# A change to a kernel

A Trainium2 kernel in raw Bass. Each change is traced through the code before it is run; then its result is given, and at the end why.

## The inputs

From the reference program:

~~~python
D_MODEL = 1024
BATCH = 1
SEQ = 256
DEPTH = 1
CHUNK = 64
Q_BLOCK = 128
EPS = 1e-6
D_ATTN = D_MODEL // 2
HEAD_DIM = 64
N_HEADS = D_ATTN // HEAD_DIM
N_IDX_HEADS = 4
IDX_DIM = 64
TOPK_MAX = 256
D_POOL = D_MODEL // 2
POOL_WINDOWS = (2, 4, 8, 16)
N_POOL_GROUPS = len(POOL_WINDOWS)
POOL_GROUP_DIM = D_POOL // N_POOL_GROUPS
N_BRANCH = 2
N_EXPERTS = 32
TOP_K_EXPERTS = 4
D_EXPERT = D_MODEL
SWIGLU_LIMIT = 7.0
SWIGLU_ALPHA = 1.702
_WIDTHS = (D_ATTN, D_ATTN, D_ATTN, N_IDX_HEADS * IDX_DIM, IDX_DIM, N_IDX_HEADS, D_POOL, N_BRANCH * D_MODEL)
D_IN_PROJ = sum(_WIDTHS)
SPLIT_OFFSETS = tuple(int(v) for v in np.cumsum(_WIDTHS)[:-1])
kernel_name = "hybrid_dsa_pool_moe_block"
_drawn_inputs = setup_inputs
def setup_inputs(seed: int = 0) -> dict:
    key = jax.random.key(seed)
    ks = jax.random.split(key, 20)
    f32 = jnp.float32
    nrm = lambda k, shape, s: jax.random.normal(k, shape, f32) * s
    return {
        "x": nrm(ks[0], (BATCH, SEQ, D_MODEL), 1.0),
        "attn_norm_g": 1.0 + nrm(ks[1], (DEPTH, D_MODEL), 0.05),
        "w_in": nrm(ks[2], (DEPTH, D_MODEL, D_IN_PROJ), D_MODEL ** -0.5),
        "q_norm_g": 1.0 + nrm(ks[3], (DEPTH, HEAD_DIM), 0.05),
        "k_norm_g": 1.0 + nrm(ks[4], (DEPTH, HEAD_DIM), 0.05),
        "pool_w": nrm(ks[5], (DEPTH, N_POOL_GROUPS, POOL_GROUP_DIM, POOL_GROUP_DIM), POOL_GROUP_DIM ** -0.5),
        "pool_b": nrm(ks[6], (DEPTH, D_POOL), 0.02),
        "pool_scale": 1.0 + nrm(ks[7], (DEPTH, D_POOL), 0.05),
        "w_branch_attn": nrm(ks[8], (DEPTH, D_ATTN, D_MODEL), D_ATTN ** -0.5),
        "w_branch_pool": nrm(ks[9], (DEPTH, D_POOL, D_MODEL), D_POOL ** -0.5),
        "w_out": nrm(ks[10], (DEPTH, D_MODEL, D_MODEL), D_MODEL ** -0.5),
        "ffn_norm_g": 1.0 + nrm(ks[11], (DEPTH, D_MODEL), 0.05),
        "router_w": nrm(ks[12], (DEPTH, D_MODEL, N_EXPERTS), D_MODEL ** -0.5),
        "router_b": nrm(ks[13], (DEPTH, N_EXPERTS), 0.01),
        "expert_w1": nrm(ks[14], (DEPTH, N_EXPERTS, D_MODEL, 2 * D_EXPERT), D_MODEL ** -0.5),
        "expert_b1": nrm(ks[15], (DEPTH, N_EXPERTS, 2 * D_EXPERT), 0.02),
        "expert_w2": nrm(ks[16], (DEPTH, N_EXPERTS, D_EXPERT, D_MODEL), D_EXPERT ** -0.5),
        "expert_b2": nrm(ks[17], (DEPTH, N_EXPERTS, D_MODEL), 0.02),
    }
def setup_inputs(seed=0):
    import zlib
    import numpy as np
    out = dict(_drawn_inputs(seed))
    spreads = {}
    factors = {'q_norm_g': 4.13, 'k_norm_g': 3.072, 'expert_b1': 5.503, 'expert_b2': 6.362}
    for name, (base, spread) in spreads.items():
        noise = np.random.default_rng([zlib.crc32(name.encode()), seed]).standard_normal(out[name].shape)
        drawn = base * np.exp(spread * noise) if base else spread * noise
        out[name] = __import__('jax').numpy.asarray(drawn.astype(out[name].dtype))
    for name, factor in factors.items():
        out[name] = (out[name] * factor).astype(out[name].dtype)
    return out
~~~

## The kernel

This version passes the check below. Parts that the changes do not touch are left out, as marked.

~~~python
from contextlib import ExitStack
import concourse.bass as bass
from concourse import mybir
F32 = mybir.dt.float32
I32 = mybir.dt.int32
ALU = mybir.AluOpType
ACT = mybir.ActivationFunctionType
AX_X = mybir.AxisListType.X
P = 128
BANK = 512
EPS = 1e-6
CHUNK = 64
# ... lines 13 to 18 left out
INADMISSIBLE = -1.0e38
TAKEN = -3.0e38
SLOTS = 64
FIRST_SLOTS = 64
def block_kernel(nc, x, attn_norm_g, w_in, q_norm_g, k_norm_g, pool_w, pool_b, pool_scale,
                 w_branch_attn, w_branch_pool, w_out, ffn_norm_g, router_w, router_b,
                 expert_w1, expert_b1, expert_w2, expert_b2, out):
    _, T, D = x.shape
    HD = q_norm_g.shape[1]
    DA = w_branch_attn.shape[1]
    H = DA // HD
# ... lines 30 to 33 left out
    TT = T // P
    KD = D // P
    KA = DA // P
    TOPK = min(TOPK_MAX, T // 4)
    KEYS = [P * (tt + 1) for tt in range(TT)]
    KEY_AT = [0, KEYS[0]]
    KEYS_ALL = sum(KEYS)
# ... lines 41 to 54 left out
    CHUNK_N = 4096
# ... lines 56 to 60 left out
    SUMS, GATES, PROBS, HIDDEN = 2, 3, 4, 7
# ... lines 62 to 64 left out
    with ExitStack() as ctx:
# ... lines 66 to 83 left out
        score = scratch(GATES, 2304, KEYS_ALL)
        iwT = score[0:IH, 0:T]
        qT = scratch(GATES, CHUNK_N - KA * T, KA * T).rearrange("p (k t) -> p k t", k=KA)
        probs = [scratch(PROBS, H * KEY_AT[tt], H * KEYS[tt]).rearrange("p (h n) -> p h n", h=H) for tt in range(TT)]
        kT = scratch(PROBS, H * KEYS_ALL, KA * T).rearrange("p (k t) -> p k t", k=KA)
        probsT_early, probsT_late = scratch(PROBS, H * KEYS_ALL, 2 * BANK), scratch(PROBS, 0, 2 * BANK)
# ... lines 90 to 96 stand in the diff
        uT = xn[:, 1, :].rearrange("p (g t) -> p g t", g=G)
        sumT = xn[:, 0, :].rearrange("p (g t) -> p g t", g=G)
        attnT = xn[:, 0, :].rearrange("p (k t) -> p k t", k=KA)
        attnS = xn[:, 1, :].rearrange("p (s k t) -> p s k t", s=4, k=KA // 2)
        pooledS = work[:, 1:3, :].rearrange("p a n -> p (a n)").rearrange("p (s k t) -> p s k t", s=4, k=KA // 2)
        mergedT = xn[:, :, :].rearrange("p a (k t) -> p (a k) t", t=T)
        x1T = work[:, 1:5].rearrange("p a (b t) -> p a b t", b=4)
        hTe, gate_e, sig_e, lin_e, actT_e = (work[:, i] for i in range(5))
        rows_e, out_e, act_e = hTe, lin_e, gate_e
        extra_slot = (work[:, 5:9, :].rearrange("p a n -> p (a n)"), xn[:, :, :].rearrange("p a n -> p (a n)"))
# ... lines 107 to 117 left out
        before = sb("before", [P, P])
# ... lines 119 to 133 left out
        head_ss = sb("head_ss", [P, 2 * TT, H])
# ... lines 135 to 139 left out
        qk_gain = sb("qk_gain", [P, 1])
# ... lines 141 to 150 left out
        bank = [ctx.enter_context(nc.psum_tensor(f"bank{i}", [P, BANK], F32)) for i in range(8)]
# ... lines 152 to 162 left out
        part_in = [sem(f"part_in{i}") for i in range(len(tail_parts))]
        def tail_in(e, c, i):
            return part_in[tail_parts.index((e, c, i))]
# ... lines 166 to 172 stand in the diff
            x1T_ps x1T_act x1T_dve rw_ok groups_ps groups_sb logits2_ps rt_top rt_exp rt_ok weight_ps weight_ok weightT_sb first_pick place_ps
            most_ok result_dve result_act stored bias_ok""".split()
        s = {n: sem(n) for n in names}
# ... lines 176 to 181 left out
        f_w, f_pick, f_ps, f_hT, f_g1, f_gate, f_sig, f_lin, f_half, f_glu, f_actT, f_actTs, f_g2, f_out, f_ids, f_rows, f_rowsT = (
            sem("f_" + n) for n in "w pick ps hT g1 gate sig lin half glu actT actTs g2 out ids rows rowsT".split())
        block = ctx.enter_context(nc.Block())
        class Chain:
            def __init__(self, eng, step):
                self.eng, self.step, self.n = eng, step, 0
            def link(self, ins):
                self.n += 1
                ins.then_inc(self.step, 1)
                self.eng.wait_ge(self.step, self.n)
# ... lines 192 to 197 left out
        def heads(ap):
            return ap.rearrange("p (h d) -> p h d", h=H)
        def inv_rms(tt):
            return stats[:, 0, TT + tt:TT + tt + 1]
# ... lines 202 to 205 left out
        def eps_heads(tt):
            return stats[:, 1, 2 * TT + 2 + tt:2 * TT + 3 + tt]
        def logit_ps(tt, h):
# ... lines 209 to 217 left out
        (KQ, VU, GA, GP, WA, WP) = range(6)
        PIECES = 6
        PIECE_BANKS = ((0, 1, 7), (2, 3, 6), (2, 3, 4), (5, 4, 3), (2, 6, 7), (5, 3, 4))
        def piece_weights(p):
            if p < WA:
                lo, hi = (block_w(i, BANK) for i in ((B_K, B_Q), (B_V, B_U), (B_G0, B_G0 + 1), (B_G0 + 2, B_G0 + 3))[p])
                return lo[:, 0:KD // 2, :], hi[:, 0:KD // 2, :], lo[:, KD // 2:KD, :], hi[:, KD // 2:KD, :]
            return quarters(block_w(B_WA + p - WA, D, KA), KA // 2, BANK)
        def piece_tokens(p):
            a11, a21, a12, a22 = quarters(hT if p < WA else (attnT, pooledT)[p - WA], (KD if p < WA else KA) // 2, P)
            return a11, a12, a21, a22
        def piece_sums(p):
# ... lines 230 to 241 stand in the diff
            if (p, i) in EARLY_SUMS:
                return s["early_sum"], EARLY_SUMS.index((p, i)) + 1
            return s["weight_sum"], WEIGHT_SUMS.index((p, i)) + 1
# ... lines 245 to 248 left out
        def kept(p, n):
            return s["kept_sb"], KEPT.index((p, n)) + 1
# ... lines 251 to 322 left out
        def gather_first(pe, tt, half, blocks=range(4)):
# ... lines 324 to 331 left out
        def transpose_put(pe, dst=ps_out):
# ... lines 333 to 359 left out
        def copy_act_wide(dst, src, blocks=slice(0, 4)):
# ... lines 361 to 545 left out
        def _(pool):
# ... lines 547 to 555 left out
            chain.link(nc.gpsimd.iota(inv_count[:, :, :], [[0, G], [1, 16]], base=1, channel_multiplier=0,
# ... lines 557 to 559 left out
            def early_sum(p, i):
                before_this = EARLY_SUMS.index((p, i))
                if before_this:
# ... lines 563 to 578 stand in the diff
            early_sum(VU, 4)
            pool.wait_ge(s["uT_sb"], 2)
            pool.wait_ge(s["inv_ok"], 1)
            src = uT
            for j in range(G):
                dst = (sumT, diffT)[j % 2]
# ... lines 585 to 587 left out
                chain.link(nc.gpsimd.tensor_tensor(dst[:, j:G, sh:T], src[:, j:G, sh:T], src[:, j:G, 0:T - sh], ALU.add))
                nc.gpsimd.tensor_tensor(diffT[:, j, 0:w], dst[:, j, 0:w], inv_count[:, j, 0:w], ALU.mult).then_inc(pool_step, 1)
                chain.n += 1
                chain.link(nc.gpsimd.tensor_scalar_mul(diffT[:, j, w:T], dst[:, j, w:T], 1.0 / w))
                nc.gpsimd.tensor_tensor(diffT[:, j, :], diffT[:, j, :], uT[:, j, :], ALU.subtract).then_inc(s["diff_ok"], 1)
                src = dst
        @block.scalar
        def _(act):
# ... lines 596 to 599 left out
            for tt in range(TT):
                act.wait_ge(x_in[tt], 16)
                nc.scalar.activation(work[:, 1 + 2 * tt:3 + 2 * tt, :].rearrange("p a n -> p (a n)"), xs[:, tt, :],
                                     ACT.Square, accum_out=stats[:, 0, tt:tt + 1]).then_inc(s["x_ss"], 1)
                act.wait_ge(s["x_ss"], tt + 1)
                nc.scalar.activation(stats[:, 0, TT + tt:TT + tt + 1], stats[:, 0, tt:tt + 1], ACT.Sqrt,
                                     bias=eps[:, 0:1], scale=1.0 / D).then_inc(s["x_rms"], 1)
            act.wait_ge(s["vec_ok"], 2)
            act.wait_ge(s["xT_ps"], 2 * TT)
            for j in range(4):
                k = 4 + j
                nc.scalar.activation(hT[:, k, P:T], bank[2 * TT - 1][:, j * P:(j + 1) * P], ACT.Copy,
                                     scale=vecs[:, V_G1 + k:V_G1 + k + 1]).then_inc(s["hT_act"], 1)
# ... lines 613 to 626 left out
            act.wait_ge(s["idx_ps"], 1)
            iq = bank[4][:, :].rearrange("p (b t) -> p b t", b=2)
            nc.scalar.copy(iqT[:, :, CHUNK:T], iq[:, :, CHUNK:T]).then_inc(s["idx_sb"], 1)
            nc.scalar.copy(iqT[:, :, 0:CHUNK], iq[:, :, CHUNK:2 * CHUNK]).then_inc(s["idx_sb"], 1)
            act.wait_ge(s["idx_ps"], 2)
            nc.scalar.copy(iwT, bank[5][ID:ID + IH, 0:T]).then_inc(s["idx_sb"], 1)
# ... lines 633 to 637 left out
            def keep1(p):
                act.wait_ge(*product_made(p, 1))
                if p:
                    act.wait_ge(s["c11_ok"], p)
                keep(p, kept1, 0, 0).then_inc(s["kept_sb"], 1)
            def keep2(p):
                act.wait_ge(*product_made(p, 6))
                if p:
                    act.wait_ge(s["c12_ok"], p)
                keep(p, kept2, 0, 0).then_inc(s["kept_sb"], 1)
            def keep5(p):
                act.wait_ge(*product_made(p, 5))
# ... lines 650 to 685 stand in the diff
                nc.scalar.copy(kT[:, :, tt * P:(tt + 1) * P], bank[tt][:, :].rearrange("p (k t) -> p k t", k=KA)).then_inc(s["kT_sb"], 1)
            def exponentials(tt):
                act.wait_ge(s["negmax"], tt + 1)
                for h in range(H):
                    nc.scalar.activation(prob(tt, h), prob(tt, h), ACT.Exp, bias=neg_max[:, tt, h:h + 1],
# ... lines 691 to 697 stand in the diff
            exponentials(1)
            def sigmoid(p, tt, half, ready, n):
                act.wait_ge(ready, n)
                dst = gates[:, tt, gate_cols(p, half)]
                src = bank[PIECE_BANKS[p][0]][:, :] if (tt, half) == (1, 0) else dst
                nc.scalar.activation(dst, src, ACT.Sigmoid, scale=inv_rms(tt)).then_inc(s["gate_sb"], 1)
            def probT_out(j):
                act.wait_ge(s["probT_ps"], j + 1)
# ... lines 706 to 713 stand in the diff
            keep2(GA)
            for j in (2, 3):
                probT_out(j)
            sigmoid(GA, 0, 1, s["c12_ok"], GA + 1)
            for j in (4, 5):
                probT_out(j)
            sigmoid(GA, 1, 1, s["c22_ok"], GA + 1)
            sigmoid(GA, 1, 0, *product_made(GA, 4))
            keep1(GP)
# ... lines 723 to 727 left out
            for b in range(2):
                act.wait_ge(s["pooled_ps"], b + 1)
                for g in (2 * b, 2 * b + 1):
                    chain.link(nc.scalar.activation(pooledT[:, g, :], bank[b][:, (g % 2) * T:(g % 2 + 1) * T], ACT.Identity,
                                                    bias=vecs[:, V_PB + g:V_PB + g + 1]))
                    nc.scalar.activation(pooledT[:, g, :], pooledT[:, g, :], ACT.Copy,
                                         scale=vecs[:, V_PS + g:V_PS + g + 1]).then_inc(s["pooled_sb"], 1)
# ... lines 735 to 745 left out
            act.wait_ge(s["c22_ok"], PIECES)
# ... lines 747 to 758 left out
            nc.scalar.activation(rms0, rms0, ACT.Sqrt, bias=part0, scale=1.0 / D).then_inc(s["x1_rms"], 1)
            for b in range(2):
                act.wait_ge(s["x1T_ps"], b + 1)
                nc.scalar.copy(x1T[:, b, :, :], bank[4 + b][:, :].rearrange("p (k t) -> p k t", k=4)).then_inc(s["x1T_act"], 1)
# ... lines 763 to 769 left out
            nc.scalar.copy(x1T[:, 2, :, :], bank[4][:, :].rearrange("p (k t) -> p k t", k=4)).then_inc(s["x1T_act"], 1)
            act.wait_ge(s["x1_ok"], 5)
            square_sum(1, 3 * BANK // 2, BANK // 2, rms1)
            nc.scalar.activation(rms1, rms1, ACT.Sqrt, bias=more1, scale=1.0 / D).then_inc(s["x1_rms"], 1)
            for tt in range(TT):
                act.wait_ge(s["rt_top"], tt + 1)
                nc.scalar.activation(rexp[:, tt, :], logit[:, tt, :], ACT.Exp, bias=rsum[:, tt, 0:1]).then_inc(s["rt_exp"], 1)
            chain.link(nc.scalar.activation(stats[:, 0, 0:1], eps[:, 0:1], ACT.Sigmoid))
            def sigmoid_gate(e):
                act.wait_ge(gate_ok, e + 1)
                nc.scalar.activation(sig_e, gate_e, ACT.Sigmoid, scale=SWIGLU_ALPHA).then_inc(sig_ok, 1)
            def rows_out(e):
                act.wait_ge(gathered, e)
                nc.scalar.copy(rows_e, ps_gather[:, :]).then_inc(rows_ok, 1)
            def actT_out(e, wide):
# ... lines 785 to 787 left out
                else:
                    nc.scalar.copy(actT_e, ps_gate[:, :]).then_inc(actT_sb, 1)
            def putT_out(e):
                act.wait_ge(put_ps, e + 1)
                nc.scalar.copy(putT[:, :], ps_out[:, 0:T]).then_inc(put_sb, 1)
# ... lines 793 to 814 left out
            for h in range(2):
                act.wait_ge(gate_ok, E + h)
                nc.scalar.activation(pairs(sig_e, h), pairs(gate_e, h), ACT.Sigmoid, scale=SWIGLU_ALPHA).then_inc(sig_ok, 1)
            act.wait_ge(put_ps, E)
            nc.scalar.copy(putT_last, ps_gather[:, 0:T]).then_inc(put_sb, 1)
# ... lines 820 to 824 left out
            nc.scalar.copy(out_last, ps_gather[:, :]).then_inc(out_ok, 1)
            act.wait_ge(s["most_ok"], 1)
            most_reg = act.value_load(most_i[0:1, 0:1], min_val=0, max_val=T)
            with act.If(most_reg > FIRST_SLOTS):
                with act.Fori(0, PASSES * E) as n:
                    act.wait_ge(f_ps, n + 1)
                    nc.scalar.copy(putT[:, :], ps_out[:, 0:T])
                    nc.scalar.copy(rows_e, ps_gather[:, :]).then_inc(f_rows, 1)
                    act.wait_ge(f_gate, n + 1)
                    nc.scalar.activation(sig_e, gate_e, ACT.Sigmoid, scale=SWIGLU_ALPHA).then_inc(f_sig, 1)
                    act.wait_ge(f_actT, n + 1)
                    nc.scalar.copy(actT_e, ps_gate[:, :]).then_inc(f_actTs, 1)
                    act.wait_ge(f_g2, n + 1)
                    nc.scalar.copy(out_e, ps_out[:, :]).then_inc(f_out, 1)
                act.wait_ge(acc_done, 2 * TT * (PASSES * E + 1))
            for tt, j in enumerate((1, 2)):
                act.wait_ge(acc_done, j + 1)
                nc.scalar.copy(xs[:, tt, (1 - tt) * BANK:(2 - tt) * BANK], acc[j][:, :]).then_inc(s["result_act"], 1)
# ... lines 843 to 847 left out
        def _(dve):
# ... lines 849 to 854 left out
            def scale_xT(tt, b):
                dve.wait_ge(s["xT_ps"], 2 * tt + b + 1)
                nc.vector.tensor_tensor(hT[:, 4 * b:4 * b + 4, tt * P:(tt + 1) * P], bank[2 * tt + b][:, :].rearrange("p (k t) -> p k t", k=4),
                                        gain[:, 4 * b:4 * b + 4, :], ALU.mult).then_inc(s["hT_dve"], 1)
            def invert_rms(tt):
                dve.wait_ge(s["x_rms"], tt + 1)
                chain.link(nc.vector.reciprocal(inv_rms(tt), inv_rms(tt)))
                nc.vector.tensor_scalar(weight[:, tt, :], ident[:, :], inv_rms(tt), None, ALU.mult).then_inc(s["inv_diag"], 1)
# ... lines 863 to 868 left out
            for tt in range(TT):
                nc.vector.tensor_scalar(inv_dot(tt), inv_rms(tt), ID ** -0.5, None, ALU.mult).then_inc(s["x_inv"], 1)
                nc.vector.tensor_scalar(inv_iw(tt), inv_rms(tt), IH ** -0.5, None, ALU.mult).then_inc(s["x_inv"], 1)
                nc.vector.tensor_scalar(eps_heads(tt), stats[:, 0, tt:tt + 1], EPS / D, EPS * EPS, ALU.mult, ALU.add).then_inc(s["x_inv"], 1)
            def token_sums(p):
# ... lines 874 to 876 left out
                chain.link(nc.vector.tensor_tensor(s2, s1, a11, ALU.subtract))
# ... lines 878 to 881 left out
            token_sums(KQ)
            dve.wait_ge(s["inv_ps"], 1)
            nc.vector.tensor_copy(inv_row, bank[7][:, 0:T]).then_inc(s["inv_row"], 1)
            chain.link(nc.vector.tensor_reduce(mod_e[:, :], ident[:, :].rearrange("p (q e) -> p e q", q=4), AX_X, ALU.add))
# ... lines 886 to 898 stand in the diff
                nc.vector.tensor_tensor(ikT[ID * r:ID * (r + 1), :], bank[5][0:ID, 0:T], inv_row[0:ID, :], ALU.mult).then_inc(s["ik_sb"], 1)
            def weight_sum(p, i):
                before_this = WEIGHT_SUMS.index((p, i))
                if before_this:
                    dve.wait_ge(s["weight_sum"], before_this)
                out, x, y = weight_terms(p, i)
                nc.vector.tensor_tensor(out, x, y, ALU.subtract).then_inc(s["weight_sum"], 1)
            def corner(p, tt, half):
                x, y, w = (bank[b][:, :] for b in PIECE_BANKS[p])
                held, held_n, ps, made_n = {(0, 0): (kept1, 1, w, 2), (0, 1): (kept2, 6, y, 3), (1, 1): (kept5, 5, x, 7)}[tt, half]
                dve.wait_ge(*kept(p, held_n))
                dve.wait_ge(*product_made(p, made_n))
                return held, ps
            def head_sum(dst, tt, half, done):
                held, ps = corner(KQ, tt, half)
                nc.vector.tensor_tensor(dst, ps, held, ALU.add).then_inc(done, 1)
            def scaled_sum(dst, tt, half, done):
                held, ps = corner(VU, tt, half)
                nc.vector.scalar_tensor_tensor(out=dst, in0=ps, scalar=inv_rms(tt), in1=held, op0=ALU.mult,
                                               op1=ALU.add).then_inc(done, 1)
# ... lines 919 to 926 stand in the diff
                dve.wait_ge(s["relu_ok"], 2 * tt + 2)
                chain.link(nc.vector.tensor_scalar(score[:, keys], relu[:, 0, keys], iw[:, tt, 0:1], None, ALU.mult))
# ... lines 929 to 946 stand in the diff
                                  bank[7][:, V_G2 - V_PB:V_G2 - V_PB + KD].rearrange("p (k c) -> p k c", k=W1_ROWS)).then_inc(s["vec_ok"], 1)
            dve.wait_ge(s["vec_ok"], 4)
# ... lines 949 to 967 stand in the diff
                for h in range(H):
                    nc.vector.tensor_tensor_reduce(
                        out=prob(tt, h), in0=logit_ps(tt, h), in1=unselected[:, KEY_AT[tt]:KEY_AT[tt] + KEYS[tt]],
                        scale=1.0, scalar=TAKEN, op0=ALU.add, op1=ALU.max, accum_out=max_l[:, tt, h:h + 1]).then_inc(s["masked"], 1)
# ... lines 972 to 979 stand in the diff
                inv = den[:, tt, :].rearrange("p (h a) -> p h a", a=1).to_broadcast([P, H, KEYS[tt]])
                nc.vector.tensor_tensor(probs[tt], probs[tt], inv, ALU.mult).then_inc(s["prob_share"], 1)
            def attn_out(tt):
                dve.wait_ge(s["attn_ps"], tt + 1)
                nc.vector.tensor_copy(attnT[:, :, tt * P:(tt + 1) * P], bank[tt][:, :].rearrange("p (k t) -> p k t", k=KA)).then_inc(s["attnT_sb"], 1)
            def gate_sum(p, tt, half, done):
                held, ps = corner(p, tt, half)
                nc.vector.tensor_tensor(gates[:, tt, gate_cols(p, half)], ps, held, ALU.add).then_inc(done, 1)
# ... lines 988 to 992 left out
            nc.vector.tensor_tensor(rw[:, :, :], rw[:, :, :], gain, ALU.mult).then_inc(s["rw_ok"], 1)
            dve.wait_ge(*block_landed(B_G0 + 2))
            dve.wait_ge(*block_landed(B_G0 + 3))
            dve.wait_ge(*product_made(GA, 5))
            weight_sum(GP, 1)
            gate_sum(GA, 0, 0, s["c11_ok"])
            dve.wait_ge(*product_made(GA, 2))
            weight_sum(GA, 4)
            dve.wait_ge(*product_made(GA, 6))
# ... lines 1002 to 1011 left out
            dve.wait_ge(*product_made(GP, 5))
# ... lines 1013 to 1015 left out
            dve.wait_ge(*product_made(GP, 2))
            weight_sum(GP, 4)
            dve.wait_ge(*block_landed(B_WP))
            dve.wait_ge(*product_made(GP, 6))
# ... lines 1020 to 1028 left out
            def merge(p, tt, half):
                g, first = gates[:, tt, gate_cols(p - 2, half)], gates[:, tt, gate_cols(GA, half)]
                if (tt, half) == (1, 0):
                    dve.wait_ge(*product_made(p, 4))
                    last = nc.vector.tensor_tensor(g, bank[PIECE_BANKS[p][0]][:, :], g, ALU.mult)
                    term = g
                else:
                    held, ps = corner(p, tt, half)
                    add = nc.vector.tensor_tensor(held, ps, held, ALU.add)
                    if (tt, half) == (1, 1):
                        add.then_inc(s["c22_read"], 1)
                        dve.wait_ge(s["c22_read"], p - GP)
# ... lines 1041 to 1049 left out
            merge(WA, 0, 0).then_inc(done[0, 0], 1)
            dve.wait_ge(*product_made(WA, 2))
            weight_sum(WA, 4)
            merge(WA, 0, 1).then_inc(done[0, 1], 1)
            merge(WA, 1, 1).then_inc(done[1, 1], 1)
            chain.link(merge(WA, 1, 0))
            dve.wait_ge(s["c11_ok"], WA + 1)
            merge(WP, 0, 0).then_inc(done[0, 0], 1)
# ... lines 1058 to 1182 left out
            with dve.If(most_reg > FIRST_SLOTS):
                with dve.Fori(0, PASSES) as r:
                    dve.wait_ge(acc_done, r * (2 * TT * E) + 2 * TT)
                    nc.vector.tensor_scalar(slot_id[:, :], slot_id[:, :], float(SLOTS), None, ALU.add).then_inc(f_ids, 1)
                    with dve.Fori(0, E) as e:
# ... lines 1188 to 1200 left out
                        nc.vector.scalar_tensor_tensor(out=lin_e, in0=lin_e, scalar=1.0, in1=gate_e, op0=ALU.add,
                                                       op1=ALU.mult).then_inc(f_half, 1)
                        dve.wait_ge(f_half, n + 1)
                        dve.wait_ge(f_sig, n + 1)
                        nc.vector.tensor_tensor(act_e, lin_e, sig_e, ALU.mult).then_inc(f_glu, 1)
                dve.wait_ge(acc_done, 2 * TT * (PASSES * E + 1))
            for tt in range(TT):
                j, cols = 3 * tt, slice(tt * BANK, (tt + 1) * BANK)
                dve.wait_ge(acc_done, j + 1)
                nc.vector.tensor_tensor(xs[:, tt, cols], xs[:, tt, cols], acc[j][:, :], ALU.add).then_inc(s["result_dve"], 1)
        @block.tensor
        def _(pe):
# ... lines 1213 to 1225 left out
            def index(half):
# ... lines 1227 to 1231 left out
                if half:
                    mm.then_inc(s["idx_ps"], 1)
# ... lines 1234 to 1236 left out
                if half:
                    mm.then_inc(s["idx_ps"], 1)
# ... lines 1239 to 1250 left out
            def product(p, n):
                x, y, w = (bank[b][:, :] for b in PIECE_BANKS[p])
                (a11, a12, a21, a22), (b11, b12, b21, b22) = piece_tokens(p), piece_weights(p)
# ... lines 1254 to 1259 stand in the diff
                mm.then_inc(s["product_ps"], 1)
            def product_1(p):
                if p == KQ:
                    pe.wait_ge(*block_landed(B_K))
                if p == VU:
                    pe.wait_ge(*block_landed(B_V))
                    pe.wait_ge(s["relu_ok"], 4)
                if p in (GA, GP):
# ... lines 1268 to 1274 stand in the diff
                    pe.wait_ge(s["gate_sb"], 4)
                if p == WP:
                    pe.wait_ge(*block_landed(B_WP))
                    pe.wait_ge(s["pooled_sb"], G)
                    pe.wait_ge(s["gate_sb"], 8)
                product(p, 1)
# ... lines 1281 to 1286 stand in the diff
                    pe.wait_ge(s["probT_sb"], 6)
                product(p, 5)
            def product_2(p):
                if p == KQ:
                    pe.wait_ge(s["inv_row"], 1)
                if p == VU:
                    pe.wait_ge(s["iw_sb"], TT)
                if p == GA:
                    pe.wait_ge(s["uT_sb"], 1)
                if p in (GP, WP):
                    pe.wait_ge(s["c12_ok"], p)
                product(p, 2)
            def product_6(p):
                pe.wait_ge(*kept(p, 1))
                pe.wait_ge(*weight_summed(p, 2))
                product(p, 6)
            def product_3(p):
                pe.wait_ge(*kept(p, 5))
                product(p, 3)
            def product_7(p):
                pe.wait_ge(*kept(p, 6))
# ... lines 1308 to 1314 stand in the diff
                pe.wait_ge(*weight_summed(p, 4))
                product(p, 4)
            product_1(KQ)
            pe.wait_ge(s["idx_sb"], 3)
            for tt in range(TT):
                mm = pe.transpose(bank[6][:, tt * IH:(tt + 1) * IH], iwT[:, tt * P:(tt + 1) * P], ident[0:IH, 0:IH])
            mm.then_inc(s["iw_ps"], 1)
            product_2(KQ)
            pe.wait_ge(s["ik_sb"], 2)
            for tt in range(TT):
# ... lines 1325 to 1329 left out
                mm.then_inc(s["dots_ps"], 1)
            product_5(KQ)
            product_6(KQ)
            product_3(KQ)
            product_7(KQ)
            product_4(KQ)
            product_1(VU)
            product_2(VU)
            product_5(VU)
# ... lines 1339 to 1373 stand in the diff
                    mm = pe.transpose(bank[4 + g // 2][:, at:at + P], u[:, tt, g * P:(g + 1) * P], ident[:, :])
                if g % 2:
                    mm.then_inc(s["uT_ps"], 1)
# ... lines 1377 to 1380 left out
            def attend(tt):
                for j in range(KA):
                    for kb in range(tt + 1):
                        for h in (2 * j, 2 * j + 1):
                            at = PROB_AT[(tt, h, kb)]
# ... lines 1386 to 1393 stand in the diff
            transpose_probs(0)
            transpose_probs(1)
            product_6(GA)
            pe.wait_ge(s["probT_sb"], 2)
            attend(0)
            product_3(GA)
# ... lines 1400 to 1402 left out
            product_7(GA)
            for j in (4, 5):
                pe.wait_ge(s["probT_sb"], j - 1)
                transpose_probs(j)
# ... lines 1407 to 1412 stand in the diff
            product_6(GP)
            product_3(GP)
            product_7(GP)
# ... lines 1416 to 1418 left out
            for g in range(G):
                mm = pe.matmul(bank[g // 2][:, (g % 2) * T:(g % 2 + 1) * T], pool_wsb[:, g, :], diffT[:, g, :], start=True, stop=True)
# ... lines 1421 to 1441 left out
            pe.wait_ge(s["c11_ok"], WP + 1)
            transpose_merged(1, 0, 0)
            pe.wait_ge(s["c12_ok"], WP + 1)
# ... lines 1445 to 1719 left out
~~~

## The check

Each version is built for the chip and then run in the instruction-level simulator with its race detector on. The run must end, and the outputs must be finite and agree with the reference within bounds. A version can fail by a data race, a semaphore race, a deadlock, NaN or inf, wrong values, a read of memory that it has not written, or a refusal by the build. The simulator fills memory that was never written with NaN and refuses most reads of bytes that still belong to an earlier tile.

## Change 1, to the kernel above

~~~diff
--- before.py
+++ after.py
@@ -90,7 +90,8 @@
         xs = sb("xs", [P, TT, D])
         xn = sb("xn", [P, TT, D])
         work = sb("work", [P, 9, BANK])
-        squares, diffT, pooledT, v = (work[:, 1], work[:, 1:3], work[:, 3:5], work[:, 5:7])
+        diffT, pooledT, v = (work[:, 1:3], work[:, 3:5], work[:, 5:7])
+        squares = [work[:, i] for i in (1, 2, 5, 6)]
         diffT = diffT.rearrange("p a (b t) -> p (a b) t", b=2)
         pooledT = pooledT.rearrange("p a (b t) -> p (a b) t", b=2)
         kn, qn, u = (xn[:, i, :].rearrange("p (a n) -> p a n", a=TT) for i in (0, 1, 0))
@@ -166,7 +167,7 @@
         chunk_used, half_used = sem("chunk_used"), sem("half_used")
         first_gathered, first_hT = sem("first_gathered"), sem("first_hT")
         names = """gain_in idx_late consts inv_ok ident_ok vec_row_ok vec_ps vec_ok x_ss x_rms x_inv inv_diag inv_ps inv_row xT_ps hT_dve hT_act
-            idx_ps ik_sb iw_ps idx_sb iw_sb kq_sq kq_ss kq_rms kq_norm dots_ps relu_ok mask_ok v_sb kT_ps kT_sb qT_ps qT_sb logit_ps masked negmax prob_ok uT_ps uT_sb
+            idx_ps ik_sb iw_ps idx_sb iw_sb kq_sq kq_ss kq_rms kq_norm dots_ps relu_ok scored mask_ok c21_ok kT_ps kT_sb qT_ps qT_sb logit_ps masked negmax prob_ok uT_ps uT_sb
             gate_sb prob_share probT_ps probT_sb attn_ps attnT_sb diff_ok
             token_sum weight_sum early_sum product_ps kept_sb
             c11_ok c12_ok c22_read c22_ok pooled_ps pooled_sb merge_ok mT_ps mT_sb out_ps x1_ok x1_rms
@@ -230,12 +231,13 @@
             a, t = (hS, wide_t) if p < WA else ((attnS, pooledS)[p - WA], branch_t[p - WA])
             return [a[:, i] for i in range(4)], t
         PRODUCTS = [(p, n) for p in (KQ, VU) for n in (1, 2, 5, 6, 3, 7, 4)] + [
-            (p, n) for p in (GA, GP) for n in (1, 5, 2, 6, 3, 7, 4)] + [
+            (GA, n) for n in (5, 1, 2, 6, 3, 7, 4)] + [(GP, n) for n in (1, 5, 2, 6, 3, 7, 4)] + [
             (WA, n) for n in (1, 5, 2, 6, 3, 7)] + [(WP, 1), (WA, 4)] + [(WP, n) for n in (5, 2, 6, 3, 7, 4)]
-        WEIGHT_SUMS = ((KQ, 1), (GA, 1), (GA, 2), (GA, 3), (GP, 1), (GA, 4), (GP, 2), (GP, 3), (WA, 1), (WA, 2), (GP, 4), (WP, 1), (WP, 2),
-                       (WA, 3), (WP, 3), (WA, 4), (WP, 4))
-        EARLY_SUMS = ((KQ, 2), (KQ, 3), (KQ, 4), (VU, 1), (VU, 2), (VU, 3), (VU, 4))
-        KEPT = [(p, n) for p in range(PIECES) for n in (1, 5, 6)]
+        WEIGHT_SUMS = ((KQ, 1), (KQ, 2), (KQ, 3), (KQ, 4), (GA, 1), (GA, 2), (GA, 3), (GP, 1), (GA, 4), (GP, 2), (GP, 3), (WA, 1), (WA, 2),
+                       (GP, 4), (WP, 1), (WP, 2), (WA, 3), (WP, 3), (WA, 4), (WP, 4))
+        EARLY_SUMS = ((VU, 1), (VU, 2), (VU, 3), (VU, 4))
+        KEPT = [(p, n) for p in range(PIECES) for n in ((5, 1, 6) if p == GA else (1, 5, 6))]
+        LAST_BANK = {KQ: 7, VU: 3}
         def product_made(p, n):
             return s["product_ps"], PRODUCTS.index((p, n)) + 1
         def weight_summed(p, i):
@@ -563,16 +565,14 @@
                     pool.wait_ge(s["early_sum"], before_this)
                 out, x, y = weight_terms(p, i)
                 nc.gpsimd.tensor_tensor(out, x, y, ALU.subtract).then_inc(s["early_sum"], 1)
-            pool.wait_ge(*weight_summed(KQ, 1))
-            early_sum(KQ, 2)
-            early_sum(KQ, 3)
-            pool.wait_ge(*product_made(KQ, 2))
-            early_sum(KQ, 4)
             pool.wait_ge(*block_landed(B_V))
             pool.wait_ge(*block_landed(B_U))
+            pool.wait_ge(*weight_summed(KQ, 4))
             pool.wait_ge(*product_made(KQ, 5))
+            pool.wait_ge(s["scored"], 1)
             early_sum(VU, 1)
             pool.wait_ge(*product_made(KQ, 6))
+            pool.wait_ge(s["scored"], 2)
             early_sum(VU, 2)
             early_sum(VU, 3)
             pool.wait_ge(*product_made(VU, 2))
@@ -650,36 +650,39 @@
                 if p:
                     act.wait_ge(s["c22_ok"], p)
                 keep(p, kept5, 1, 1).then_inc(s["kept_sb"], 1)
-            def square_heads(n, src, tt):
-                if n:
-                    act.wait_ge(s["kq_ss"], n)
-                nc.scalar.activation(squares, src, ACT.Square).then_inc(s["kq_sq"], 1)
+            def square_heads(n, src):
+                nc.scalar.activation(squares[n], src, ACT.Square).then_inc(s["kq_sq"], 1)
+            def root_heads(n):
                 act.wait_ge(s["kq_ss"], n + 1)
-                nc.scalar.activation(head_ss[:, n, :], head_ss[:, n, :], ACT.Sqrt, bias=eps_heads(tt),
+                nc.scalar.activation(head_ss[:, n, :], head_ss[:, n, :], ACT.Sqrt, bias=eps_heads(n % TT),
                                      scale=1.0 / HD).then_inc(s["kq_rms"], 1)
             keep1(KQ)
             act.wait_ge(s["iw_ps"], 1)
             act.wait_ge(s["x_inv"], 3 * TT)
             for tt in range(TT):
                 nc.scalar.activation(iw[:, tt, :], bank[6][:, tt * IH:(tt + 1) * IH], ACT.Copy, scale=inv_iw(tt)).then_inc(s["iw_sb"], 1)
-            act.wait_ge(s["c11_ok"], 1)
-            square_heads(0, kn[:, 0, :], 0)
             for tt in range(TT):
                 act.wait_ge(s["dots_ps"], tt + 1)
                 for r in range(2):
                     src = bank[2 + 2 * tt + r][:, 0:2 * KEYS[tt]].rearrange("p (b n) -> p b n", b=2)
                     dst = relu[:, r:IH:2, KEY_AT[tt]:KEY_AT[tt] + KEYS[tt]]
                     nc.scalar.activation(dst, src, ACT.Relu, scale=inv_dot(tt)).then_inc(s["relu_ok"], 1)
+            act.wait_ge(s["c11_ok"], 1)
+            square_heads(0, kn[:, 0, :])
             keep5(KQ)
             keep2(KQ)
             act.wait_ge(*product_made(KQ, 4))
-            square_heads(1, bank[0][:, :], 1)
+            nc.scalar.copy(kn[:, 1, :], bank[LAST_BANK[KQ]][:, :]).then_inc(s["c21_ok"], 1)
             keep1(VU)
+            act.wait_ge(s["c21_ok"], 2)
+            square_heads(1, kn[:, 1, :])
             act.wait_ge(s["c12_ok"], 1)
-            square_heads(2, qn[:, 0, :], 0)
+            square_heads(2, qn[:, 0, :])
             act.wait_ge(s["c22_ok"], 1)
-            square_heads(3, qn[:, 1, :], 1)
+            square_heads(3, qn[:, 1, :])
             keep5(VU)
+            for n in range(2 * TT):
+                root_heads(n)
             keep2(VU)
             for tt in range(TT):
                 act.wait_ge(s["kT_ps"], tt + 1)
@@ -691,7 +694,7 @@
                                          accum_out=den[:, tt, h:h + 1]).then_inc(s["prob_ok"], 1)
             exponentials(0)
             act.wait_ge(*product_made(VU, 4))
-            nc.scalar.activation(v[:, 1, :], bank[2][:, :], ACT.Copy, scale=inv_rms(1)).then_inc(s["v_sb"], 1)
+            nc.scalar.activation(v[:, 1, :], bank[LAST_BANK[VU]][:, :], ACT.Copy, scale=inv_rms(1)).then_inc(s["c21_ok"], 1)
             for b in range(2):
                 act.wait_ge(s["uT_ps"], b + 1)
                 nc.scalar.copy(uT[:, 2 * b:2 * b + 2, :], bank[4 + b][:, :].rearrange("p (g t) -> p g t", g=2)).then_inc(s["uT_sb"], 1)
@@ -706,8 +709,8 @@
                 if j >= 4:
                     act.wait_ge(s["attn_ps"], 1)
                 nc.scalar.copy(probT(j), bank[6 + j % 2][:, :]).then_inc(s["probT_sb"], 1)
+            keep5(GA)
             keep1(GA)
-            keep5(GA)
             for j in (0, 1):
                 probT_out(j)
             sigmoid(GA, 0, 0, s["c11_ok"], GA + 1)
@@ -886,13 +889,14 @@
             build_bias_pick(0).then_inc(s["bias_ok"], 1)
             dve.wait_ge(s["consts"], 2 + G)
             nc.vector.reciprocal(inv_count[:, :, :], inv_count[:, :, :]).then_inc(s["inv_ok"], 1)
-            def norm_heads(n, src, dst):
+            def head(n):
+                return (kn, qn)[n // TT][:, n % TT, :]
+            def sum_squares(n):
                 dve.wait_ge(s["kq_sq"], n + 1)
-                nc.vector.tensor_reduce(head_ss[:, n, :], heads(squares), AX_X, ALU.add).then_inc(s["kq_ss"], 1)
-                dve.wait_ge(s["kq_rms"], n + 1)
-                chain.link(nc.vector.reciprocal(head_ss[:, n, :], head_ss[:, n, :]))
+                nc.vector.tensor_reduce(head_ss[:, n, :], heads(squares[n]), AX_X, ALU.add).then_inc(s["kq_ss"], 1)
+            def norm_heads(n):
                 inv = head_ss[:, n, :].rearrange("p (h a) -> p h a", a=1).to_broadcast([P, H, HD])
-                nc.vector.tensor_tensor(heads(dst), heads(src), inv, ALU.mult).then_inc(s["kq_norm"], 1)
+                nc.vector.tensor_tensor(heads(head(n)), heads(head(n)), inv, ALU.mult).then_inc(s["kq_norm"], 1)
             dve.wait_ge(s["inv_row"], 1)
             dve.wait_ge(s["idx_ps"], 2)
             for r in range(2):
@@ -919,8 +923,10 @@
             dve.wait_ge(*block_landed(B_K))
             dve.wait_ge(*block_landed(B_Q))
             weight_sum(KQ, 1)
+            weight_sum(KQ, 2)
             head_sum(kn[:, 0, :], 0, 0, s["c11_ok"])
-            norm_heads(0, kn[:, 0, :], kn[:, 0, :])
+            weight_sum(KQ, 3)
+            weight_sum(KQ, 4)
             dve.wait_ge(s["iw_sb"], TT)
             for tt in range(TT):
                 keys = slice(KEY_AT[tt], KEY_AT[tt] + KEYS[tt])
@@ -929,18 +935,24 @@
                 for h in range(1, IH):
                     chain.link(nc.vector.scalar_tensor_tensor(out=score[:, keys], in0=relu[:, h, keys], scalar=iw[:, tt, h:h + 1],
                                                               in1=score[:, keys], op0=ALU.mult, op1=ALU.add))
-                chain.link(nc.vector.memset(score[0:CHUNK, keys.stop - CHUNK:keys.stop], INADMISSIBLE))
+                nc.vector.memset(score[0:CHUNK, keys.stop - CHUNK:keys.stop], INADMISSIBLE).then_inc(s["scored"], 1)
+                dve.wait_ge(s["scored"], tt + 1)
                 for _ in range(TOPK // 8):
                     chain.link(nc.vector.max(top8[:, tt, :], score[:, keys]))
                     chain.link(nc.vector.match_replace(out=score[:, keys], in_to_replace=top8[:, tt, :],
                                                        in_values=score[:, keys], imm_value=TAKEN))
             nc.vector.tensor_scalar(unselected, score, (TAKEN + INADMISSIBLE) / 2, NOT_SELECTED,
                                     ALU.is_gt, ALU.mult).then_inc(s["mask_ok"], 1)
+            dve.wait_ge(s["c21_ok"], 1)
+            nc.vector.tensor_tensor(kn[:, 1, :], bank[PIECE_BANKS[KQ][0]][:, :], kn[:, 1, :], ALU.add).then_inc(s["c21_ok"], 1)
             head_sum(qn[:, 0, :], 0, 1, s["c12_ok"])
             head_sum(qn[:, 1, :], 1, 1, s["c22_ok"])
-            norm_heads(1, bank[0][:, :], kn[:, 1, :])
-            norm_heads(2, qn[:, 0, :], qn[:, 0, :])
-            norm_heads(3, qn[:, 1, :], qn[:, 1, :])
+            for n in range(2 * TT):
+                sum_squares(n)
+            dve.wait_ge(s["kq_rms"], 2 * TT)
+            chain.link(nc.vector.reciprocal(head_ss[:, :, :], head_ss[:, :, :]))
+            for n in range(2 * TT):
+                norm_heads(n)
             dve.wait_ge(s["vec_ps"], 2)
             nc.vector.tensor_copy(vecs[:, V_PB:V_G2], bank[7][:, 0:V_G2 - V_PB]).then_inc(s["vec_ok"], 1)
             nc.vector.tensor_copy(vecs[:, V_G2:V_G2 + KD].rearrange("p (c k) -> p k c", k=W1_ROWS),
@@ -949,19 +961,18 @@
             chain.link(nc.vector.tensor_tensor(qk_gain[:, :], vecs[:, V_QK:V_QK + 1], vecs[:, V_QK + 1:V_QK + 2], ALU.mult))
             chain.link(nc.vector.tensor_scalar(qk_gain[:, :], qk_gain[:, :], HD ** -0.5, None, ALU.mult))
             scaled_sum(v[:, 0, :], 0, 0, s["c11_ok"])
+            dve.wait_ge(s["kT_ps"], TT)
+            scaled_sum(u[:, 0, :], 0, 1, s["c12_ok"])
+            for tt in range(TT):
+                dve.wait_ge(s["qT_ps"], tt + 1)
+                nc.vector.tensor_scalar(qT[:, :, tt * P:(tt + 1) * P], bank[4 + tt][:, :].rearrange("p (k t) -> p k t", k=KA),
+                                        qk_gain[:, 0:1], None, ALU.mult).then_inc(s["qT_sb"], 1)
             dve.wait_ge(*block_landed(B_G0))
             dve.wait_ge(*block_landed(B_G0 + 1))
             dve.wait_ge(*product_made(VU, 5))
             dve.wait_ge(*weight_summed(VU, 2))
             weight_sum(GA, 1)
-            dve.wait_ge(*product_made(VU, 6))
-            dve.wait_ge(*weight_summed(VU, 4))
-            weight_sum(GA, 2)
-            for tt in range(TT):
-                dve.wait_ge(s["qT_ps"], tt + 1)
-                nc.vector.tensor_scalar(qT[:, :, tt * P:(tt + 1) * P], bank[4 + tt][:, :].rearrange("p (k t) -> p k t", k=KA),
-                                        qk_gain[:, 0:1], None, ALU.mult).then_inc(s["qT_sb"], 1)
-            scaled_sum(u[:, 0, :], 0, 1, s["c12_ok"])
+            scaled_sum(u[:, 1, :], 1, 1, s["c22_ok"])
             dve.wait_ge(s["mask_ok"], 1)
             def mask_logits(tt):
                 dve.wait_ge(s["logit_ps"], tt + 1)
@@ -972,8 +983,13 @@
                 dve.wait_ge(s["masked"], H * (tt + 1))
                 nc.vector.tensor_scalar(neg_max[:, tt, :], max_l[:, tt, :], -1.0, None, ALU.mult).then_inc(s["negmax"], 1)
             mask_logits(0)
-            scaled_sum(u[:, 1, :], 1, 1, s["c22_ok"])
             mask_logits(1)
+            dve.wait_ge(s["c21_ok"], 3)
+            nc.vector.scalar_tensor_tensor(out=v[:, 1, :], in0=bank[PIECE_BANKS[VU][0]][:, :], scalar=inv_rms(1), in1=v[:, 1, :],
+                                           op0=ALU.mult, op1=ALU.add).then_inc(s["c21_ok"], 1)
+            dve.wait_ge(*product_made(VU, 6))
+            dve.wait_ge(*weight_summed(VU, 4))
+            weight_sum(GA, 2)
             def share(tt):
                 dve.wait_ge(s["prob_ok"], H * (tt + 1))
                 chain.link(nc.vector.reciprocal(den[:, tt, :], den[:, tt, :]))
@@ -1254,6 +1270,8 @@
                 (s1, s2, s3, s4), (t1, t2) = piece_sums(p)
                 a, b, ps, start = {1: (a11, b11, x, True), 5: (s1, t1, y, True), 2: (a12, b21, w, True), 6: (s2, t2, x, False),
                                    3: (s4, b22, y, False), 7: (s3, b12, x, False), 4: (a22, b21, x, False)}[n]
+                if n == 4 and p in LAST_BANK:
+                    ps, start = bank[LAST_BANK[p]][:, :], True
                 K = a.shape[1]
                 for k in range(K):
                     mm = pe.matmul(ps, a[:, k, :], b[:, k, :], start=(start and k == 0), stop=(k == K - 1), skip_group_check=True)
@@ -1268,7 +1286,8 @@
                     pe.wait_ge(*block_landed(B_G0 + 2 * (p - GA)))
                     pe.wait_ge(*block_landed(B_G0 + 2 * (p - GA) + 1))
                 if p == GA:
-                    pe.wait_ge(s["v_sb"], 1)
+                    pe.wait_ge(s["c22_ok"], 2)
+                    pe.wait_ge(s["c21_ok"], 4)
                 if p == WA:
                     pe.wait_ge(*block_landed(B_WA))
                     pe.wait_ge(s["attnT_sb"], TT)
@@ -1281,6 +1300,8 @@
             def product_5(p):
                 pe.wait_ge(*weight_summed(p, 1))
                 pe.wait_ge(s["token_sum"], (2, 2, 2, 2, 4, 6)[p])
+                if p == GA:
+                    pe.wait_ge(s["c21_ok"], 3)
                 if p in (GP, WP):
                     pe.wait_ge(s["c11_ok"], p)
                 if p == WA:
@@ -1308,7 +1329,11 @@
                 pe.wait_ge(*weight_summed(p, 3))
                 product(p, 7)
             def product_4(p):
-                if p < WA:
+                if p == KQ:
+                    pe.wait_ge(s["c11_ok"], 1)
+                elif p == VU:
+                    pe.wait_ge(s["c12_ok"], 2)
+                elif p < WA:
                     pe.wait_ge(s["c22_ok"], p + 1)
                 else:
                     pe.wait_ge(s["c22_read"], p - GP)
@@ -1339,35 +1364,35 @@
             product_6(VU)
             def transpose_kq(n):
                 src, dst, done = (kn, bank[n], s["kT_ps"]) if n < TT else (qn, bank[2 + n], s["qT_ps"])
+                pe.wait_ge(s["kq_norm"], n + 1)
                 for j in range(KA):
                     mm = pe.transpose(dst[:, j * P:(j + 1) * P], src[:, n % TT, j * P:(j + 1) * P], ident[:, :])
                 mm.then_inc(done, 1)
             pe.wait_ge(s["vec_row_ok"], 16 * 5)
-            pe.wait_ge(s["c11_ok"], 1)
+            pe.wait_ge(s["c21_ok"], 1)
             pe.transpose(bank[7][:, 0:V_G2 - V_PB], vec_rows[:, :], ident[0:V_G2 - V_PB, 0:V_G2 - V_PB])
             for a in range(W1_ROWS):
                 at = V_G2 - V_PB + a * W1_CHUNKS
                 mm = pe.transpose(bank[7][:, at:at + W1_CHUNKS], every(g2_rows, W1_ROWS, a), ident[0:W1_CHUNKS, 0:W1_CHUNKS])
             mm.then_inc(s["vec_ps"], 1)
-            pe.wait_ge(s["kq_norm"], 2 * TT)
+            product_3(VU)
             for n in range(2 * TT):
                 transpose_kq(n)
-            product_3(VU)
             def attention_logits(tt):
                 for h in range(H):
                     rows = slice(HD * (h % 2), HD * (h % 2 + 1))
                     mm = pe.matmul(logit_ps(tt, h), qT[rows, h // 2, tt * P:(tt + 1) * P], kT[rows, h // 2, 0:KEYS[tt]],
                                    start=True, stop=True)
                 mm.then_inc(s["logit_ps"], 1)
+            product_7(VU)
             pe.wait_ge(s["kT_sb"], TT)
             pe.wait_ge(s["qT_sb"], TT)
             attention_logits(0)
-            product_7(VU)
             pe.wait_ge(s["c11_ok"], 2)
             attention_logits(1)
             product_4(VU)
             pe.wait_ge(s["masked"], H)
-            pe.wait_ge(s["c12_ok"], 2)
+            pe.wait_ge(s["c22_ok"], 2)
             for g in range(G):
                 for tt in range(TT):
                     at = (g % 2) * T + tt * P
@@ -1386,8 +1411,8 @@
                             mm = pe.matmul(bank[tt][HD * (h % 2):HD * (h % 2 + 1), j * P:(j + 1) * P], v[:, kb, h * HD:(h + 1) * HD],
                                            probT(at // BANK)[:, at % BANK:at % BANK + P], start=(kb == 0), stop=(kb == tt), skip_group_check=True)
                 mm.then_inc(s["attn_ps"], 1)
+            product_5(GA)
             product_1(GA)
-            product_5(GA)
             product_2(GA)
             pe.wait_ge(s["masked"], 2 * H)
             pe.wait_ge(s["prob_share"], 1)
@@ -1407,6 +1432,7 @@
             product_4(GA)
             product_1(GP)
             pe.wait_ge(s["probT_sb"], 6)
+            pe.wait_ge(s["c21_ok"], 4)
             attend(1)
             product_5(GP)
             product_2(GP)
~~~

### Trace

1. The hunks, in order.
- `squares` goes from `work[:, 1]` to four slices, work 1, 2, 5 and 6.
- Semaphore `v_sb` goes; `scored` and `c21_ok` come.
- `PRODUCTS` and `KEPT` put 5 before 1 for GA. KQ sums 2 to 4 move to `WEIGHT_SUMS`. `LAST_BANK` is {KQ: 7, VU: 3}.
- GpSimd drops the KQ sums and gains waits on `weight_summed(KQ, 4)` and `scored`.
- ScalarE splits `square_heads` from `root_heads`, moves the first square after the relus, copies bank 7 to kn[:,1], makes v[:,1] from bank 3, and swaps keep5 and keep1 of GA.
- VectorE splits the norm, moves the sums, and adds two c21 additions.
- TensorE sends product 4 to `LAST_BANK`, changes the waits of products 1, 4 and 5, and reorders transposes, product 3, product 7 and logits. `attend(1)` waits `c21_ok` 4.

2. Arithmetic of product 4. For KQ, x=0, y=1, w=7. Product 1 starts bank 0, and 6 and 7 add to it; 4 used to add too. Now 4 starts bank 7, and VectorE forms `bank[0] + kn[:, 1]`, where kn[:,1] holds bank 7. The sum has the same terms. For VU the result is bank2·inv + (bank3·inv), which equals the old scaled sum. Each VectorE instruction has one PSUM input, as the Trainium skill's page "PSUM — Partial Sum Buffer" demands. `start=True` clears bits only in bank 7 or 3, where no group is still accumulating.

3. Is bank 7 free for KQ product 4? Its previous reader is `head_sum(kn[:, 0, :], 0, 0, ...)`, which reads w. Product 4 waits `c11_ok` 1, incremented by that read. The next writer is the vector transpose, which waits `c21_ok` 1, incremented by the ScalarE copy out. Logits reach any bank only after `qT_sb` TT, issued behind VectorE's reads of `vec_ps`. Bank 7 holds.

4. Bank 0 now has late readers on VectorE: the c21 addition and c22's `head_sum`. The next writer is `transpose_kq(0)`, waiting `kq_norm` 1. That increment follows `kq_rms` 4, then kq_ss 4, then kq_sq 4, whose squares waited `c21_ok` 2 and `c22_ok` 1. Ordered. Bank 1's c12 read is covered by `c12_ok` 1 on the same path.

5. VU has x=2, y=3, w=6. Product 4 starts bank 3; its last reader is c12 (`u[:, 0]`), and product 4 waits `c12_ok` 2. ScalarE reads bank 3 after `product_made(VU, 4)` and increments c21_ok to 3. GA product 5 writes y=3 and waits 3. GA product 1 writes bank 2, read by c22 and c21; it waits `c22_ok` 2 and `c21_ok` 4. GA product 2 writes bank 4 and waits `uT_sb` 1. No bank is shared without an edge.

6. Can `c21_ok` be met by the wrong increment? ScalarE makes 1; VectorE waits 1 and makes 2; ScalarE waits 2 before it can reach 3; VectorE waits 3 and makes 4. The four form one chain. `scored` has a single engine, values 1 and 2.

7. Counts by list. `kept_sb`: ScalarE issues KQ 1,5,6 then VU 1,5,6 then GA 5,1,6, which is `KEPT` as edited: kept(GA,5)=7, kept(GA,1)=8. `product_ps`: TensorE runs `product_5(GA)`, `product_1(GA)`, `product_2(GA)`, giving 15, 16, 17. `weight_sum`: VectorE issues KQ 1..4 as 1..4, then GA 1, GA 2. `early_sum`: VU 1..4. All agree.

8. Weight sums on moved engines. Product 2 reads b21 and product 4's operand is that same b21, so KQ sum 4 may overwrite it only after product 2. It follows `head_sum`, whose `corner` waits `product_made(KQ, 2)`. `weight_terms` is left out; each sum waits for the previous one. GpSimd's VU 1 overwrites t1 after `weight_summed(KQ, 4)` and product 5; VU 2 overwrites t2 after product 6. GA 1 waits product VU 5 and VU sum 2; GA 2 waits product VU 6 and VU sum 4. Both buffers are free when taken.

9. The new squares slices. Work 5 and 6 are v[:,0] and v[:,1]. VectorE writes v[:,0] after its own `sum_squares(2)` and after `kq_rms` 4. ScalarE writes v[:,1] after `root_heads(3)` waited `kq_ss` 4. Work 1 and 2 become diffT only after `uT_sb` 2, much later on ScalarE. Where `relu` and the kept buffers lie is left out; score begins at 2304 of the GATES slot, with room for relu, iqT and ikT below it (1536+512+256), so nothing printed places them in work.

10. The early write of kn[:,1], i.e. xn[:,0,512:]. It happens while VectorE scores. Its readers are the c21 addition (wait 1), the square (wait 2) and the transpose (`kq_norm` 2). u overlays kn, and `scaled_sum(u[:, 0, :]...)` waits `kT_ps` TT, so both kn transposes are done; u[:,1] follows. TensorE reads u after `c22_ok` 2, which VectorE reaches after c12.

11. The norm. `eps_heads(n % TT)` gives 0,1,0,1 for kn0, kn1, qn0, qn1, matching the old arguments. One linked reciprocal covers head_ss [P,4,H] after `kq_rms` 4, so the ScalarE roots are visible; `norm_heads` then reads it behind the chain wait. `memset` on score is followed by a wait on `scored` tt+1 before `max`.

12. Is there a cycle? ScalarE needs `c11_ok` 1 before keep5(KQ); VectorE gives it from keep1 and product 2. Product 3(KQ) then gets kept 5. Relus need dots, issued before product 5. VectorE's selection needs iw and relu, then `c21_ok` 1 from product 4, which needs c11 and sum 4, both earlier. TensorE's VU 5 and 6 need GpSimd, which needs `scored` 1 and 2, before any VectorE wait on VU. keep1(VU) precedes ScalarE's wait on c21 2; keep5(VU) precedes the roots, and VU 5 is issued before the transposes wait for norms.

13. Later part. VectorE's u0 needs product 3(VU), now issued before the transposes, and keep2(VU), which needs only product 6. qT follows, then logits 0 behind product 7; u1 needs product 7 only. Exponentials(0) lead to v1, which needs product 4 and hence c12 2. VectorE waits c21 3 after mask 1, whose logits 1 precede product 4 and need `c11_ok` 2. GA 1 waits for c21 4, then share(0) proceeds. GA 5 needs sum GA 1, already made. No loop appears.

14. attend(0) reads only v[:,0], covered by `c11_ok` 2; attend(1) waits `c21_ok` 4. The definition of `block_landed` and the DMAs that load the blocks are left out and cannot be checked.

15. Nothing found is a fault. The riskiest new access is GA product 1 overwriting bank 2 while VectorE still needs it for v[:,1]; `pe.wait_ge(s["c21_ok"], 4)` closes it. The second is the early kn[:,1] copy, closed among printed uses. What is left is the unseen placement of buffers and the DMA reuse waits. The forecast is a pass.

Verdict before the run: it passes the check (chance of passing: 85 in 100).

### Result

The version passed the check. It also gave the right result on a Trainium2 chip.

## Why change 1 passed

A near version failed with a data race:

~~~text
RaceCondition: Single-core race (core 0)
WRITE(xn) without proper synchronization with prior op READ(xn) which is PE instruction #114, but this WRITE is only synchronized with PE instructions through #113.
Prior Instruction I-1944 :  PE Matmult wait:S[kq_norm]>=1 out=[dt.float32@bank0_set:[[512, 128], [1, 128]]] in=[dt.float32@ident_set:[[128, 128], [1, 128]], dt.float32@xn_set:[[2048, 128], [1, 128]]] start_tensor_calc=True stop_tensor_calc=True is_transpose=True tile_size=(128, 128) tile_position=(0, 0) 
[cut]
~~~

From that version to this one:

~~~diff
--- before.py
+++ after.py
@@ -962,4 +962,5 @@
             chain.link(nc.vector.tensor_scalar(qk_gain[:, :], qk_gain[:, :], HD ** -0.5, None, ALU.mult))
             scaled_sum(v[:, 0, :], 0, 0, s["c11_ok"])
+            dve.wait_ge(s["kT_ps"], TT)
             scaled_sum(u[:, 0, :], 0, 1, s["c12_ok"])
             for tt in range(TT):
~~~

The place where the near version broke is the reuse of `xn[:, 0, :]`. `kn` and `u` are both views of it, by `for i in (0, 1, 0)`. Normalised keys are read there by TensorE in `transpose_kq(0)` and `transpose_kq(1)`; VectorE then writes `u[:, 0, :]` over `kn[:, 0, :]`.

The old order put `product_3(VU)` after all the transposes. `scaled_sum(u[:, 0, :], 0, 1, ...)` waits in `corner` on `product_made(p, made_n)`, here product 3, so that count also covered the reads of `kn`. The change moves `product_3(VU)` ahead of the transposes, and that cover disappears. The new `dve.wait_ge(s["kT_ps"], TT)` replaces it: each of the two key transposes increments `kT_ps` once, and TT is 2.

The near version lacks only that line. Its message names the pair's read: PE #114, a transpose with `wait:S[kq_norm]>=1` from `xn` into `bank0`, which is the first of `transpose_kq(0)`. The write is ordered only through #113, likely the last matmul of product 3. The message does not print the writer; it is likely the `u[:, 0, :]` sum.

The deciding rule, from the code and the message, is that a wait covers TensorE work only up to the instruction that increments. The real chip run of this version also gave the right result; no chip run of the near version is shown.

The trace in hindsight. The forecast was right. Step 10 decided it: it names the overlay of u on kn and the `kT_ps` TT wait, though it does not say that moving product 3 ahead of the transposes, together with moving the `u[:, 0, :]` sum ahead of the `qT_ps` waits, made the wait necessary, and step 15 ranks other accesses as riskiest. False in step 13: "keep2(VU), which needs only product 6"; it also waits `c12_ok` 1 and stands behind the roots, which wait `kq_ss`. Also "u1 needs product 7 only"; `corner` waits kept(VU, 5) too. Neither makes a cycle. Step 10's list of the readers of kn[:,1] is incomplete: `norm_heads(1)` also reads it, and writes it in place, on VectorE before the transpose's `kq_norm` 2. Steps 8, 9 and 14 rest partly on left-out lines (`weight_terms`, the placement of relu, the definition of `block_landed` and the DMAs that load the blocks), and step 5 closes every bank although `logit_ps` is left out. The pass settles these doubts for this version.

To carry over. When a product is moved ahead of other TensorE reads, check each wait on that product's count: an overwrite that relied on it to cover those reads needs a wait on a later increment.
